# A change to a kernel

A Trainium2 kernel in raw Bass. Each change is traced through the code before it is run; then its result is given, and at the end why.

## The inputs

From the reference program:

~~~python
D_MODEL = 1024
BATCH = 1
SEQ = 512
DEPTH = 1
GRID_W = 64
CTX_LEN = 256
MIX_W = D_MODEL
NA_HEADS = 8
NA_HEAD_DIM = 64
NA_W = NA_HEADS * NA_HEAD_DIM
NA_KH = 8
NA_KW = 16
SGU_GROUPS = 8
SGU_W = MIX_W - NA_W
SGU_GROUP_DIM = SGU_W // SGU_GROUPS
SGU_CHUNK = 128
IN_COLS = 3 * NA_W + 2 * SGU_W
N_GROUPS = 4
EXPERTS_PER_GROUP = 4
N_EXPERTS = N_GROUPS * EXPERTS_PER_GROUP
TOP_K = 2
D_EXPERT = D_MODEL // 2
N_MOD = 6
EPS = 1e-6
DEPTH_2 = 2
D_MIX = D_MODEL
D_CONV = D_MIX // 4
D_LRU = D_MIX // 4
D_ATTN = D_MIX // 2
CONV_KERNEL = 31
LRU_HEADS = 4
LRU_HEAD_DIM = D_LRU // LRU_HEADS
LRU_CONV = 4
LRU_C = 8.0
HEAD_DIM = 64
N_Q_HEADS = D_ATTN // HEAD_DIM
N_KV_HEADS = 2
GQA_REP = N_Q_HEADS // N_KV_HEADS
KV_DIM = N_KV_HEADS * HEAD_DIM
WINDOW = 128
BLOCK = 128
REL_BUCKETS = 32
REL_MAX_DIST = 128
D_FF = 2816
ALPHA = (2.0 * DEPTH_2) ** 0.25
BETA = (8.0 * DEPTH_2) ** -0.25
LN_EPS = 1e-5
D_IN = 2 * D_CONV + 2 * D_LRU + D_ATTN + 2 * KV_DIM
def setup_inputs(seed=0):
    out = dict(first_inputs(seed))
    for name, value in second_inputs(seed + 1).items():
        if name != "x":
            out[name + "_2"] = value
    return out
def setup_inputs(seed=0):
    import zlib
    import numpy as np
    out = dict(_drawn_inputs(seed))
    spreads = {}
    factors = {'q_gain': 8.0,
     'k_gain': 8.0,
     'rpb': 8.0,
     'sgu_ln': 200.0,
     'sgu_b': 200.0,
     'out_gain': 16.587,
     'rg_b': 200.0,
     're_b': 200.0,
     'conv_dw_b_2': 8.0,
     'conv_ln_g_2': 3.138,
     'conv_ln_b_2': 8.0,
     'lru_conv_b_2': 3.857,
     'lru_ba_2': 64.0,
     'lru_bx_2': 31.638,
     'attn_sinks_2': 23.436,
     'rg_w': 2.889,
     're_w': 3.533,
     'w1': 2.746,
     'rel_bias_2': 2.782}
    for name, (base, spread) in spreads.items():
        noise = np.random.default_rng([zlib.crc32(name.encode()), seed]).standard_normal(out[name].shape)
        drawn = base * np.exp(spread * noise) if base else spread * noise
        out[name] = __import__('jax').numpy.asarray(drawn.astype(out[name].dtype))
    for name, factor in factors.items():
        out[name] = (out[name] * factor).astype(out[name].dtype)
    return out
~~~

## The kernel

This version passes the check below. Parts that the changes do not touch are left out, as marked.

~~~python
import concourse.bass as bass
from concourse import mybir
from contextlib import ExitStack
import numpy as np
import math
f32 = mybir.dt.float32
f32r = mybir.dt.float32r
ALU = mybir.AluOpType
ACT = mybir.ActivationFunctionType
AX = mybir.AxisListType
ds = bass.ds
P = 128
SEQ = 512
D = 1024
KC = D // P
TB = SEQ // P
HALF = 512
LAYERS = 2
D_FF = 2816
FC = D_FF // P
# ... lines 21 to 43 left out
GRID = 64
KW = 16
RP = 2 * GRID - 1
NDR = 15
WCOLS = 32
QCOLS = 16
# ... lines 50 to 52 left out
GROUPS, EPG, EXPERTS = 4, 4, 16
D_EXP = 512
MAX_BLOCKS = 23
# ... lines 56 to 59 left out
    def __init__(self, at, pairs=0):
        self.at, self.pairs, self.slot = at, pairs, at % 2
# ... lines 62 to 67 left out
        self.nc, self.A, self.PS = nc, A, PS
        self.rows = nc.dram_tensor("dist_rows", [QH, P, DIST], f32, kind="Internal").ap()
        self.bucket_hot, self.relb = room[0:32, 0, 0:DIST], room[0:32, 0, DIST:DIST + QH]
        self.mask, self.by_dist = room[:, 0, HALF:HALF + DIST], room[:, 1, 0:DIST]
        self.wide = room[0:32, 1, HALF:HALF + P]
        self.loaded, self.widened, self.product, self.ready, self.stored = [sem("dist_" + n) for n in ("loaded", "widened", "product", "ready", "stored")]
# ... lines 74 to 94 left out
def shared(nc, ctx):
    S = Shared()
    sb = lambda n, shape, dt=f32: ctx.enter_context(nc.sbuf_tensor(n, shape, dt))
    sem = lambda n: ctx.enter_context(nc.semaphore(n))
    S.xtok = sb("xtok", [P, TB, D])
    S.xT_hi = sb("xT_hi", [P, KC, SEQ], f32r)
    S.xT_lo = sb("xT_lo", [P, KC, SEQ], f32r)
    S.raw = sb("w_raw", [P, 4, D])
    S.whi = sb("w_part_hi", [P, 2, D], f32r)
    S.wlo = sb("w_part_lo", [P, 2, D], f32r)
    S.ident = sb("identity", [P, P])
    S.PS = ctx.enter_context(nc.psum_tensor("PS", [P, 8, 512], f32))
    S.w_loaded = [sem("w_loaded0"), sem("w_loaded1")]
    S.w_hi, S.w_lo, S.w_used = sem("w_hi_ready"), sem("w_lo_ready"), sem("w_used")
    return S
def first_block(nc, ctx0, S, A, stop=None):
    xtok, xT_hi, xT_lo, raw, whi, wlo, ident, PS = S.xtok, S.xT_hi, S.xT_lo, S.raw, S.whi, S.wlo, S.ident, S.PS
    w_loaded, w_hi, w_lo, w_used = S.w_loaded, S.w_hi, S.w_lo, S.w_used
    ctx = ctx0.enter_context(ExitStack())
    own_sems = []
    def sem(n):
        own_sems.append(nc.alloc_semaphore(n))
        return own_sems[-1]
    def sb(c, n, shape, dt=f32):
        return c.enter_context(nc.sbuf_tensor(n, shape, dt))
# ... lines 120 to 123 left out
    def split_hi(t):
        nc.scalar.wait_ge(w_loaded[t.slot], t.loads())
        if t.plus(-1) > 0:
            nc.scalar.wait_ge(w_used, t.plus(-1))
        nc.scalar.activation(whi[:, t.slot, :], raw[:, t.slot, :], ACT.Copy).then_inc(w_hi, 1)
    def split_lo(t):
        nc.vector.wait_ge(w_hi, t.plus(1))
        nc.vector.tensor_tensor(wlo[:, t.slot, :], raw[:, t.slot, :], whi[:, t.slot, :].bitcast(f32), ALU.subtract).then_inc(w_lo, 1)
    def product(out, a, a_at, b, b_at, first, last):
        nc.tensor.matmul(out, a[0][a_at], b[0][b_at], start=first, stop=False)
        nc.tensor.matmul(out, a[0][a_at], b[1][b_at], start=False, stop=False)
        return nc.tensor.matmul(out, a[1][a_at], b[0][b_at], start=False, stop=last)
# ... lines 136 to 144 left out
    ys = nc.dram_tensor("expert_rows", [MAX_BLOCKS * P, D], f32, kind="Internal").ap()
    xs_rows = nc.dram_tensor("slot_rows", [(MAX_BLOCKS + 1) * P, D], f32, kind="Internal").ap()
    s_in, s_c, s_cb, s_scb = sem("x_loaded"), sem("c_loaded"), sem("c_silu"), sem("c_bcast")
    ADA_LOADS = ((0, 4), (4, 8), (8, 12), (12, 14), (14, 16))
    s_aw = [sem(f"ada_w{k}") for k in range(len(ADA_LOADS))]
    s_brow, s_x = sem("ada_bias_rows"), sem("x_in")
    s_cl, a_hi, a_lo, a_used = sem("c_parts"), sem("ada_hi"), sem("ada_lo"), sem("ada_used")
    s_rows, s_wide, s_out, s_xn = sem("ada_rows"), sem("ada_spread"), sem("ada_out"), sem("x_normed")
# ... lines 153 to 174 left out
    with nc.Block() as block:
# ... lines 176 to 192 left out
        def _(act):
            def rows_out(n):
                act.wait_ge(a_used, KC * (n + 1) - WHOLE)
                nc.scalar.activation(five_rows[0:4, n, :], PS[0:4, rows_bank[n]:rows_bank[n] + 2, :].rearrange("p a n -> p (a n)"), ACT.Copy).then_inc(s_rows, 1)
# ... lines 197 to 303 left out
        kc, of_ctx = i % KC, i // KC
# ... lines 305 to 308 left out
        src, b, s, (hi, _), full = chunk(i)
# ... lines 310 to 315 left out
        nc.scalar.activation(hi, src, ACT.Identity, bias=b, scale=s).then_inc(hi1, 1)
    def modulate_dve(dve, i):
        src, b, s, (hi, lo), full = chunk(i)
# ... lines 319 to 328 left out
    late = ((3, 0.0), (4, 1.0), (5, 0.0), (2, 0.0))
# ... lines 330 to 583 left out
    S.distance_rows = DistanceRows(nc, raw, sem, A, PS)
# ... lines 585 to 600 left out
    with nc.Block() as block:
# ... lines 602 to 736 left out
        def _(dve):
# ... lines 738 to 758 left out
            def finish(u):
                h = u // 2
                dve.wait_ge(a_o, u + 1)
                at = u % 2 * 2
                V.tensor_tensor(ona[:, at:at + 2, h * HD:(h + 1) * HD], PS[:, 6 + u % 2, 0:2 * P].rearrange("p (b d) -> p b d", d=P)[:, :, h % 2 * HD:(h % 2 + 1) * HD],
                                dn[:, u % 4, :].unsqueeze(2).to_broadcast([P, 2, HD]), ALU.mult).then_inc(a_oo, 1)
# ... lines 765 to 797 left out
                    V.tensor_scalar(ug[:, b, :], ug[:, b, :], ssum[:, b:b + 1], None, ALU.mult)
            finish(PAIRS_ - 1)
    s_sr, tr5, hi5, rd5 = [sem("mrg_" + n) for n in ("root", "tr", "hi", "ready")]
    s_late_in = sem("late_rows_loaded")
# ... lines 802 to 807 stand in the diff
            nc.gpsimd.memset(sqb[:, 0:2, :], 0.0).then_inc(s_z2, 1)
            pool.wait_ge(s_z2, 1)
            pool.dma_start(xs_rows.rearrange("(j p) d -> p j d", p=P),
                           sqb[:, 0:2, :].rearrange("p a n -> p (a n)").unsqueeze(1).to_broadcast([P, MAX_BLOCKS + 1, D])).then_inc(s_xsz, 16)
# ... lines 812 to 821 left out
        def _(act):
            def turn(i):
# ... lines 824 to 829 left out
                nc.scalar.activation(xT_hi[:, kc, :], PS[:, 4 + i % 4, :], ACT.Copy, scale=out_gT[:, kc:kc + 1]).then_inc(hi5, 1)
# ... lines 831 to 839 left out
            nc.scalar.activation(ssum[:, 0:TB], ssum[:, 0:TB], ACT.Sqrt, bias=eps6[:, 0:1], scale=1.0 / HALF).then_inc(s_sr, 1)
# ... lines 841 to 851 left out
        def _(dve):
# ... lines 853 to 890 left out
            for b in range(TB):
                dve.wait_ge(s_rows, b + 1)
                residual(b, 1)
        @block.tensor
        def _(pe):
# ... lines 896 to 904 left out
            for n in range(8):
# ... lines 906 to 910 left out
                for b in range(TB):
# ... lines 912 to 914 left out
                    if n == 7:
                        last.then_inc(s_rows, 1)
# ... lines 917 to 931 left out
    moe = ExitStack()
    hf = sb(moe, "h_ffn", [P, TB, D])
    slots = sb(moe, "slots", [P, 2, TB])
    slot_i = sb(moe, "slot_index", [P, 2, TB], mybir.dt.int32)
# ... lines 936 to 941 stand in the diff
    def e_raw(s):
        s %= RAW
        if 4 <= s < 8:
# ... lines 945 to 954 left out
    def part(flat, more, s):
        s %= PART
        return more[:, s, :] if s < 2 else flat[:, s - 2, :]
    e_whi = lambda s: part(flat_hi, whi, s)
    e_wlo = lambda s: part(flat_lo, wlo, s)
    e_hi, e_lo, e_used, e_sc, e_xs, e_xt, e_xh, e_xl, e_sl, e_hd, e_tr, e_hh, e_hl, e_y, e_st, e_all = [
        sem("ex_" + n) for n in ("hi", "lo", "used", "rows_scattered", "rows_loaded", "rows_tr", "rows_hi", "rows_lo", "silu", "hid", "tr",
                                 "hT_hi", "hT_lo", "y", "store", "all_stored")]
    e_half, e_half_hi, e_half_lo = [sem("ex_first_half_" + n) for n in ("tr", "hi", "lo")]
    class At:
        def __init__(self, j, n, back=0, turns=None):
            self.first = isinstance(j, int) and j == back
            self.n = n
            self.slot = n if self.first else FIRST + n
            turns = turns if turns is not None else 0 if self.first else j - (1 + back)
            done = n + 1 if self.first else FIRST + n + 1
            self.done = turns * NT + done
            self.free = turns * NT + (done - PART)
            self.loads = turns * 16 + 16 * (self.slot // RAW + 1)
    def tail(engine):
        near, last = [engine.value_load(plan[0:1, at:at + 1], min_val=EXPERTS - 2, max_val=MAX_BLOCKS) for at in (26, 25)]
        return lambda n: At(None, n, turns=near), lambda n: At(None, n, turns=last), last
    def wait_lo(engine, t):
        engine.wait_ge(e_lo, t.done)
    def expert_lo(t):
        nc.vector.wait_ge(e_hi, t.done)
        nc.vector.tensor_tensor(e_wlo(t.slot), e_raw(t.slot), e_whi(t.slot).bitcast(f32), ALU.subtract).then_inc(e_lo, 1)
    def scatter(i):
        k, b = i // TB, i % TB
        nc.gpsimd.indirect_dma_start(out=xs_rows[:, :], out_offset=bass.IndirectOffsetOnAxis(ap=slot_i[:, k, b:b + 1], axis=0), in_=hf[:, b, :], in_offset=None).then_inc(e_sc, 16)
# ... lines 985 to 992 left out
    lower = sb(rt, "before", [P, P])
    ones = sb(rt, "ones_rt", [P, P])
    first4 = sb(rt, "first4", [P, 4])
    jrow = sb(rt, "block_numbers", [P, P])
    lgT = sb(rt, "logitsT", [20, SEQ])
# ... lines 998 to 1000 left out
    r1 = sb(rt, "r1", [P, 4, TB])
    r16 = sb(rt, "r16", [P, 8, TB, 16])
    unit16 = sb(rt, "ones_row", [P, 16])
    cnt = sb(rt, "counts", [P, 6, 16])
    jk = sb(rt, "slot_constants", [P, 2, 16])
    over = sb(rt, "over", [P, 16, 3])
# ... lines 1007 to 1014 stand in the diff
        sp.dma_start(rbT[0:4, :], A["rg_b"][0].unsqueeze(1)).then_inc(q_ld, 16)
        sp.dma_start(rbT[4:20, :], A["re_b"][0].rearrange("g e -> (g e)").unsqueeze(1)).then_inc(q_ld, 16)
        for n in range(FIRST - 2):
            load_up(sp, n, slice(0, 1), n)
        for n in range(RAW - FIRST):
            load_up(sp, FIRST + n, slice(1, 2), n)
        sp.wait_ge(q_n, TB)
        for n in range(FIRST - 2, FIRST):
            load_up(sp, n, slice(0, 1), n)
        sp.dma_start(gf_row[:, :], late_rows[2, :].partition_broadcast(P)).then_inc(gf_loaded, 16)
    def router_pool(pool):
# ... lines 1026 to 1028 left out
        pool.drain().then_inc(q_x, 1)
        pool.wait_ge(q_slots, 1)
        for i in range(5):
            scatter(i)
    def router_act(act):
        def expert_hi(n):
            t = At(0, n)
            act.wait_ge(e_ld[t.slot % RAW], t.loads)
            nc.scalar.activation(e_whi(t.slot), e_raw(t.slot), ACT.Copy).then_inc(e_hi, 1)
        for kc in range(0, KC, 2):
            act.wait_ge(q_tr, kc + 1)
            nc.scalar.activation(hfT[:, kc, :], PS[:, kc, :], ACT.Copy).then_inc(q_ev, 1)
        for b in range(TB):
            act.wait_ge(q_n, b + 1)
            nc.scalar.activation(hf_hi[:, b, :], hf[:, b, :], ACT.Copy).then_inc(q_hh, 1)
        act.wait_ge(q_lgT, 1)
        nc.scalar.activation(lgT[:, :], PS[0:20, 0, :], ACT.Identity, bias=rbT[:, 0:1]).then_inc(q_lgT_out, 1)
        for n in range(3):
            expert_hi(n)
        act.wait_ge(q_e1, 2)
        nc.scalar.activation(r1[:, 2, :], r1[:, 1, :], ACT.Exp).then_inc(q_e2, 1)
        nc.scalar.activation(r80[:, 5, 0:TB, :], r80[:, 4, 0:TB, :], ACT.Exp).then_inc(q_e2, 1)
        for n in range(3, PART):
            expert_hi(n)
        for h in range(2):
            act.wait_ge(q_in, h + 1)
            nc.scalar.activation(xs_tok[:, h * HALF:(h + 1) * HALF], PS[:, 6 + h, :], ACT.Copy).then_inc(q_xs, 1)
# ... lines 1056 to 1063 left out
        for kc in range(KC):
# ... lines 1065 to 1083 left out
    def router_dve(dve):
        V = nc.vector
        TT, TS, STT = V.tensor_tensor, V.tensor_scalar, V.scalar_tensor_tensor
        dr = dve.drain
# ... lines 1088 to 1099 left out
        for kc in range(1, KC, 2):
# ... lines 1101 to 1112 left out
        top_1, top_2, gap, which = [top[:, k, :] for k in range(4)]
# ... lines 1114 to 1145 left out
        dve.wait_ge(q_rk, 1)
# ... lines 1147 to 1176 left out
        V.tensor_copy(slot_i[:, :, :], slots[:, :, :]).then_inc(q_slots, 1)
        TT(r1[:, 0, :], slots[:, 0, :], slots[:, 1, :], ALU.min)
        dr()
        TT(in_first[:, :, :], jrow[:, :].unsqueeze(1).to_broadcast([P, TB, P]), r1[:, 0, :].unsqueeze(2).to_broadcast([P, TB, P]), ALU.is_equal).then_inc(q_slots, 1)
        TT(bj[:, :, :], cnt[:, 2, :].unsqueeze(1).to_broadcast([P, 24, 16]), jmore[:, 0, :].unsqueeze(2).to_broadcast([P, 24, 16]), ALU.is_le)
        dr()
        V.tensor_reduce(bjf[:, 0:24], bj[:, :, :], AX.X, ALU.add)
        dr()
        STT(bjf[:, 0:24], bjf[:, 0:24], float(EXPERTS - 1), jmore[:, 1, :], ALU.min, ALU.add)
        for at, more in ((24, 0), (25, 1), (26, 2)):
            TS(bjf[:, at:at + 1], cnt[:, 2, 15:16], float(EXPERTS - more), None, ALU.add)
        dr()
# ... lines 1189 to 1194 stand in the diff
        V.tensor_reduce(r1[:, 1, :], r80[:, 5, 0:TB, :], AX.X, ALU.add)
        TS(r1[:, 3, :], r1[:, 2, :], 1.0, None, ALU.add)
        dr()
        TT(r1[:, 3, :], r1[:, 3, :], r1[:, 1, :], ALU.mult)
# ... lines 1199 to 1207 stand in the diff
    KE = D_EXP // P
    sb(ex, "line_pad_rows", [P, 48])
    yb = sb(ex, "y_buf", [P, D])
    xs_hi = sb(ex, "rows_T_hi", [P, KC, P], f32r)
    xs_lo = sb(ex, "rows_T_lo", [P, KC, P], f32r)
    sl = sb(ex, "silu_e", [P, D_EXP])
# ... lines 1214 to 1220 stand in the diff
            sp.dma_start(xs_tok[:, :], xs_rows[ds(j * P, P), :]).then_inc(e_xs, 16)
        for n in range(RAW - FIRST, FIRST):
            wait_lo(sp, At(0, n - RAW + FIRST))
            load_up(sp, FIRST + n, slice(1, 2), n)
        sp.wait_ge(q_plan, 1)
        n_blocks = sp.value_load(plan[0:1, 24:25], min_val=EXPERTS, max_val=MAX_BLOCKS)
        Near, Last, before_last = tail(sp)
# ... lines 1228 to 1230 left out
        for k in range(4):
            wait_lo(sp, At(0, k + 4))
            load_down(sp, FIRST + 8 + k, slice(0, 1), k)
        with sp.Fori(2, n_blocks) as j:
            e = sp.value_load(plan[0:1, ds(j, 1)], min_val=0, max_val=EXPERTS - 1)
            for n in range(8):
                wait_lo(sp, At(j, n, 1))
# ... lines 1238 to 1242 left out
            for k in range(4):
                wait_lo(sp, At(j, 8 + k, 1))
                load_down(sp, FIRST + 8 + k, ds(e, 1), k)
        sp.wait_ge(e_xt, n_blocks)
        rows(n_blocks)
        e = sp.value_load(plan[0:1, ds(n_blocks - 1, 1)], min_val=0, max_val=EXPERTS - 1)
        for k in range(4):
            wait_lo(sp, Near(k))
            load_down(sp, FIRST + k, ds(e, 1), k)
# ... lines 1252 to 1261 stand in the diff
        def rows_T(n, more):
            if more:
                pe.wait_ge(e_xs, 16 * n - 16)
            for kc in range(KC):
                if kc == KC // 2 and not more:
                    last.then_inc(e_half, 1)
                if kc % (KC // 2) == 0 and not more:
                    pe.wait_ge(q_xs, 2 * kc // KC + 1)
                last = nc.tensor.transpose(PS[:, kc // 4, (kc % 4) * P:(kc % 4 + 1) * P], xs_tok[:, kc // 2 * 2 * P:(kc // 2 + 1) * 2 * P].rearrange("t (p k) -> t k p", k=2)[:, kc % 2, :], ident[:, :])
            last.then_inc(e_xt, 1)
        def up(t):
            n = t.n
            wait_lo(pe, t)
            for kk in range(2):
                kc = n % 4 * 2 + kk
                last = product(PS[:, 2 + n // 4, :], XS, (slice(None), kc), (e_whi(t.slot), e_wlo(t.slot)), (slice(None), slice(kk * D_EXP, (kk + 1) * D_EXP)), kc == 0, kc == KC - 1)
            last.then_inc(e_used, 1)
        def down(t, k):
            wait_lo(pe, t)
            for h in range(2):
                last = product(PS[:, 6 + h, :], HT, (slice(None), k), (e_whi(t.slot), e_wlo(t.slot)), (slice(None), slice(h * HALF, (h + 1) * HALF)), k == 0, k == KE - 1)
            last.then_inc(e_used, 1)
        def hidden_T(n):
# ... lines 1285 to 1294 stand in the diff
            up(At(0, n))
            if n == 5:
                rows_T(2, True)
        with pe.Fori(1, n_blocks) as j:
            pe.wait_ge(e_hd, j + 1)
            pe.wait_ge(e_xl, j + 1)
            for n in range(8):
                up(At(j, n))
                if n == 0:
                    hidden_T(j)
                if n == 5:
                    rows_T(j + 2, True)
            pe.wait_ge(e_hl, j)
            pe.wait_ge(e_y, j)
            for k in range(KE):
# ... lines 1310 to 1320 stand in the diff
            act.dma_start(ys[ds(n * P - P, P), :], yb[:, :]).then_inc(e_st, 16)
        def hi(t):
            act.wait_ge(e_ld[t.slot % RAW], t.loads)
            if not (t.first and t.n < PART):
                act.wait_ge(e_used, t.free)
            nc.scalar.activation(e_whi(t.slot), e_raw(t.slot), ACT.Copy).then_inc(e_hi, 1)
        def rows_hi(n):
            act.wait_ge(e_xt, n)
            nc.scalar.activation(xs_hi[:, :, :].rearrange("p k n -> p (k n)"), PS[:, 0:2, :].rearrange("p a n -> p (a n)"), ACT.Copy).then_inc(e_xh, 1)
        def hidden_hi(n):
            act.wait_ge(e_tr, n)
            nc.scalar.activation(hT_hi[:, :, :].rearrange("p k n -> p (k n)"), PS[:, 4, :], ACT.Copy).then_inc(e_hh, 1)
        def silu(n, t):
            act.wait_ge(e_used, t.done)
            act.wait_ge(e_hd, n)
            nc.scalar.activation(sl[:, :], PS[:, 2, :], ACT.Silu).then_inc(e_sl, 1)
        for h in range(2):
            act.wait_ge(*((e_half, 1) if h == 0 else (e_xt, 1)))
            nc.scalar.activation(xs_hi[:, 4 * h:4 * h + 4, :].rearrange("p k n -> p (k n)"), PS[:, h, :], ACT.Copy).then_inc(e_xh if h else e_half_hi, 1)
        act.wait_ge(q_plan, 1)
        n_blocks = act.value_load(plan[0:1, 24:25], min_val=EXPERTS, max_val=MAX_BLOCKS)
        Near, Last, before_last = tail(act)
        for n in range(PART, FIRST):
            hi(At(0, n))
        def turn(j, first):
# ... lines 1346 to 1351 left out
            act.wait_ge(e_used, At(j, 7, 1).done)
# ... lines 1353 to 1358 left out
            if not first:
                send(j - 1)
            silu(j + 1, At(j, 3))
            hi(At(j, 10))
            hi(At(j, 11))
        turn(1, True)
        with act.Fori(2, n_blocks) as j:
            turn(j, False)
        for k in range(4):
# ... lines 1368 to 1379 stand in the diff
        def rows_lo(n):
            dve.wait_ge(e_xh, n)
            V.tensor_tensor(xs_lo[:, :, :].rearrange("p k n -> p (k n)"), PS[:, 0:2, :].rearrange("p a n -> p (a n)"), xs_hi[:, :, :].rearrange("p k n -> p (k n)").bitcast(f32), ALU.subtract).then_inc(e_xl, 1)
        def hidden(n, t):
            dve.wait_ge(e_sl, n)
            dve.wait_ge(e_used, t.done)
            V.tensor_tensor(hid[:, :], sl[:, :], PS[:, 3, :], ALU.mult).then_inc(e_hd, 1)
        def hidden_lo(n):
            dve.wait_ge(e_hh, n)
            V.tensor_tensor(hT_lo[:, :, :].rearrange("p k n -> p (k n)"), PS[:, 4, :], hT_hi[:, :, :].rearrange("p k n -> p (k n)").bitcast(f32), ALU.subtract).then_inc(e_hl, 1)
        def rows_out(n, done):
            dve.wait_ge(e_used, done)
            dve.wait_ge(e_st, 16 * n)
            V.tensor_tensor(yb[:, :], PS[:, 6:8, :].rearrange("p a n -> p (a n)"), gf_row[:, :], ALU.mult).then_inc(e_y, 1)
        V.sem_inc(e_st, 16)
        V.sem_inc(e_y, 1)
        V.sem_inc(e_hd, 1)
# ... lines 1397 to 1404 stand in the diff
        def turn(j, first):
            for n in range(5 if first else 2):
                lo(At(j, n))
            hidden(j, At(j, 7, 1))
            rows_lo(j + 1)
            for n in range(5 if first else 2, 7):
                lo(At(j, n))
# ... lines 1412 to 1417 left out
        with dve.Fori(2, n_blocks) as j:
            turn(j, False)
        lo(Last(0))
        lo(Last(1))
        hidden(n_blocks, Near(7))
        rows_out(before_last, Near(11).done)
# ... lines 1424 to 1433 stand in the diff
    def finish():
        nc.clear_and_free_semaphores(own_sems)
        nc.all_engine_barrier()
    S.finish_first = finish
# ... lines 1438 to 1444 left out
CUT = SEQ // 2
class Part:
    def __init__(self, n, hi, lo, used, free, first=0, turns=0):
        self.n, self.hi, self.lo = n, hi, lo
# ... lines 1449 to 1453 left out
def second_block(nc, ctx, S, A, out):
    xtok, xT_hi, xT_lo, ident, PS = S.xtok, S.xT_hi, S.xT_lo, S.ident, S.PS
    whi, wlo = S.whi, S.wlo
    def sem(n):
        return ctx.enter_context(nc.semaphore(n))
    def sb(c, n, shape, dt=f32):
        return c.enter_context(nc.sbuf_tensor(n, shape, dt))
    flat = lambda t: t.rearrange("p a n -> p (a n)")
# ... lines 1462 to 1468 left out
    def split_hi(t):
        nc.scalar.wait_ge(w_loaded[t.n % 4], t.loads)
        if t.free is not None:
            nc.scalar.wait_ge(w_used, t.free)
        nc.scalar.activation(t.hi, raw[t.n % 4], ACT.Copy).then_inc(w_hi, 1)
    def split_lo(t):
        nc.vector.wait_ge(w_hi, t.made)
        nc.vector.tensor_tensor(t.lo, raw[t.n % 4], t.hi.bitcast(f32), ALU.subtract).then_inc(w_lo, 1)
    def product(out, a, a_at, b, b_at, first, last):
        nc.tensor.matmul(out, a[0][a_at], b[0][b_at], start=first, stop=False, skip_group_check=True)
        nc.tensor.matmul(out, a[0][a_at], b[1][b_at], start=False, stop=False, skip_group_check=True)
        return nc.tensor.matmul(out, a[1][a_at], b[0][b_at], start=False, stop=last, skip_group_check=True)
# ... lines 1481 to 1484 left out
    FIRST = [0, 66, 88, 154, 220, 242]
# ... lines 1486 to 1493 left out
    def ffn_tile(s, k, h=None, tail=None, turns=0):
# ... lines 1495 to 1497 left out
        if k < 2 * UP_HEAD:
            at = FC - 12 + 2 * (k - 2)
# ... lines 1500 to 1558 left out
    def sums(b, h):
        at = xtok[:, b, h * HALF:(h + 1) * HALF]
# ... lines 1561 to 1576 left out
    def ln_finish_dve(dve, s, half, rows_done=None):
        at = slice(2 * half, 2 * half + 2)
# ... lines 1579 to 1592 left out
    def transposes(pe, s, half):
        if s:
            pe.wait_ge(ln_done, 2 * (s - 1) + half + 1)
        else:
            pe.wait_ge(rows_in, 2 * half + 2)
        for kc in (0, 4, 1, 5, 2, 6, 3, 7):
# ... lines 1599 to 1601 left out
    def turn_act(act, s, half, kc):
# ... lines 1603 to 1607 left out
        nc.scalar.activation(xT_hi[:, kc, cols], src, ACT.Copy).then_inc(xT_hi_ready, 1)
    def turn_dve(dve, s, half, kc):
        src, cols = turned(half, kc)
        n = (2 * s + half) * KC
        dve.wait_ge(xT_hi_ready, n + kc + 1)
        nc.vector.tensor_tensor(xT_lo[:, kc, cols], src, xT_hi[:, kc, cols].bitcast(f32), ALU.subtract).then_inc(xT_ready, 1)
    F = {n: sem(f"ffn_{n}") for n in ("silu_done", "sum_done", "h_hi_ready", "h_ready")}
# ... lines 1615 to 1620 stand in the diff
    meanvar = sb(ctx, "ln_meanvar", [P, TB, 2])
    rstd = sb(ctx, "ln_rstd", [P, TB])
    eps = sb(ctx, "ln_eps", [P, 1])
    sinks = sb(ctx, "sinks", [P, QH])
    ones_ch = sb(ctx, "ones_channels", [P, P])
    def ffn(s):
# ... lines 1627 to 1629 left out
        with ExitStack() as c:
            sb(c, f"line_pad{s}", [P, 48])
            h_hi = sb(c, f"h_hi{s}", [P, FC, SEQ], f32r)
            h_lo = sb(c, f"h_lo{s}", [P, FC, SEQ], f32r)
            silu = sb(c, f"silu{s}", [P, 2, SEQ])
            hsum = sb(c, f"hsum{s}", [P, 2, SEQ])
            H = (h_hi, h_lo)
# ... lines 1637 to 1642 stand in the diff
                def __init__(self, q, turns=0):
                    self.q, self.turns = q, turns
                    whole = q >= 2 * UP_HEAD
                    i = q - UP_HEAD if whole else q % UP_HEAD
# ... lines 1647 to 1653 left out
                    self.done = q0 + q + 1 + 2 * turns
            with nc.Block() as block:
                @block.gpsimd
                def _(pool):
                    if s == 0:
# ... lines 1659 to 1665 stand in the diff
                @block.sync
                def _(sp):
                    if s == 0:
                        S.experts_sp(sp, lambda k: load_tile(sp, Unplaced(k), up_src(0, 0, k % 2, k // 2)))
                        for b in range(TB):
                            sp.wait_ge(y_in[b], 32)
# ... lines 1672 to 1680 left out
                    if final:
                        rows = out[0].rearrange("(b p) d -> p b d", p=P)
                        for b in range(TB):
                            sp.wait_ge(rows_final, b + 1)
                            sp.dma_start(rows[:, b, :], xtok[:, b, :]).then_inc(stored, 16)
                        sp.wait_ge(stored, 16 * TB)
                @block.scalar
                def _(act):
                    def unit(w):
                        act.wait_ge(w_used, w.gate)
                        if w.q >= 2:
                            act.wait_ge(f["sum_done"], w.done - 2)
# ... lines 1693 to 1703 stand in the diff
                    else:
                        split_hi(T(2))
                        ln_root_act(act, s - 1, 1)
                        split_hi(T(3))
                    unit(Unit(0))
                    split_hi(T(4))
                    split_hi(T(5))
# ... lines 1711 to 1732 left out
                    else:
# ... lines 1734 to 1737 left out
                        split_hi(ahead.tiles[1])
                @block.vector
                def _(dve):
                    V = nc.vector
                    def unit(w):
                        dve.wait_ge(f["silu_done"], w.done)
                        dve.wait_ge(w_used, w.up)
# ... lines 1745 to 1770 stand in the diff
                        split_lo(T(3))
                        ln_finish_dve(dve, s - 1, 1)
                    unit(Unit(0))
                    split_lo(T(4))
# ... lines 1775 to 1794 left out
                    dve.wait_ge(w_used, T(N_UP + FC // 2 - 1).used)
# ... lines 1796 to 1816 left out
                def _(pe):
                    def unit(w, half=None):
                        for g, t in enumerate(w.tiles):
                            pe.wait_ge(w_lo, t.made)
                            if w.q >= 2:
                                pe.wait_ge(f["sum_done"], w.done - 2)
                            elif w.q == 1 and s:
                                pe.wait_ge(ln_var, 2 * s)
                            for kc in range(KC):
                                if half is not None and g == 0:
                                    pe.wait_ge(xT_ready, (2 * s + half) * KC + kc + 1)
# ... lines 1828 to 1836 stand in the diff
                    unit(Unit(3))
                    unit(Unit(4), 1)
                    for q in range(5, 8):
                        unit(Unit(q))
                    with pe.Fori(0, (FC - UP_HEAD) // 2) as ii:
                        for c2 in range(2):
                            unit(Unit(8 + c2, ii))
                    def down(n, blocks, last_of_second=False):
                        half, kp = n // (FC // 2), n % (FC // 2)
                        t = T(N_UP + n)
                        pe.wait_ge(w_lo, t.made)
                        if half == 0:
                            pe.wait_ge(f["h_ready"], q0 + 2 * kp + UP_HEAD + 2)
                        for b in blocks:
                            for kk in range(2):
                                kc = 2 * kp + kk
                                last = product(PS[:, (0 if half else 4) + b, :], H, (slice(None), kc, slice(b * P, (b + 1) * P)), (t.hi, t.lo),
                                               (slice(None), slice(kk * HALF, (kk + 1) * HALF)), kc == 0, kk == 1 and (last_of_second if blocks == (2, 3) else kp == FC // 2 - 1))
                        last.then_inc(w_used, 1)
# ... lines 1856 to 1871 left out
    def mixer(s):
# ... lines 1873 to 1876 left out
        with ExitStack() as c:
# ... lines 1878 to 1925 left out
            with nc.Block() as block:
# ... lines 1927 to 2070 left out
                def _(dve):
# ... lines 2072 to 2084 left out
                    def gated(half):
                        at = slice(half * CUT, (half + 1) * CUT)
# ... lines 2087 to 2090 left out
                    def tap(k, half=None):
                        at = slice(0, SEQ) if half is None else slice(half * CUT, (half + 1) * CUT)
# ... lines 2093 to 2169 left out
            with nc.Block() as block:
# ... lines 2171 to 2178 left out
                def _(pe):
                    def scores(u):
                        p, at = u % 2, 2 * (u % 2)
# ... lines 2182 to 2419 left out
def constants():
    i = np.arange(P)
    at = np.arange(3 * P)
# ... lines 2423 to 2438 left out
def laid_out(inputs):
# ... lines 2440 to 2450 left out
    qr, qc, kr, kc = np.ogrid[0:NB_ROWS, 0:QCOLS, 0:NB_ROWS, 0:WCOLS]
    def window(b):
        start = np.clip(QCOLS * b + qc - KW // 2, 0, GRID - KW)
        col = W_FROM[b] + kc
        at = np.where((col >= start) & (col < start + KW), GRID - 1 + col - QCOLS * b - qc, RP)
# ... lines 2456 to 2471 left out
def build(nc, A, out):
    with ExitStack() as ctx:
        S = shared(nc, ctx)
# ... lines 2475 to 2487 left out
~~~

## The check

Each version is built for the chip and then run in the instruction-level simulator with its race detector on. The run must end, and the outputs must be finite and agree with the reference within bounds. A version can fail by a data race, a semaphore race, a deadlock, NaN or inf, wrong values, a read of memory that it has not written, or a refusal by the build. The simulator fills memory that was never written with NaN and refuses most reads of bytes that still belong to an earlier tile.

## Change 1, to the kernel above

~~~diff
--- before.py
+++ after.py
@@ -802,6 +802,10 @@
     s_n, s_rows, s_sum = sem("mrg_norm"), sem("mrg_rows_out"), sem("mrg_rows_summed")
     MERGE_ORDER = [4, 5, 6, 7, 0, 1, 2, 3]
     s_z2, s_xsz = sem("zeros_set_again"), sem("slots_cleared")
+    spent = [s_c, s_cb, s_scb, s_brow, s_x, s_cl, a_hi, a_lo, a_used, s_rows, s_wide, s_out]
+    nc.clear_and_free_semaphores(spent)
+    for old in spent:
+        own_sems.remove(old)
     with nc.Block() as block:
         @block.gpsimd
         def _(pool):
@@ -936,6 +940,8 @@
     gates = sb(moe, "gates", [P, 2, TB])
     gf_row = sb(moe, "gf_row", [P, D])
     plan = sb(moe, "plan", [P, 32], mybir.dt.int32)
+    late_slot_i = sb(moe, "slot_index_late", [P, 32], mybir.dt.int32)
+    late = sb(moe, "late_constants", [P, 32])
     RAW, PART, FIRST, NT = 12, 6, 8, 12
     raw_more = sb(moe, "expert_w_raw", [P, RAW - 4, D])
     e_ld = [sem(f"ex_loaded{k}") for k in range(RAW)]
@@ -1007,8 +1013,8 @@
     jmore = sb(rt, "block_constants", [P, 2, 24])
     bj = sb(rt, "by_block", [P, 24, 16])
     bjf = sb(rt, "by_block_sum", [P, 32])
-    q_ld, q_n, q_tr, q_ev, q_ev_v, q_lgT, q_lgT_out, q_lg, q_e1, q_e2, q_m, q_rk, q_x, q_hh, q_slots, q_in, q_xs, q_plan = [sem("rt_" + n) for n in (
-        "loaded", "norm", "tr", "evac", "evac_v", "logitsT", "logitsT_out", "logits", "exp_in", "exp_out", "mask", "rank", "ones_set", "rows_hi", "slots", "first_hot", "first_rows", "plan_set")]
+    q_ld, q_n, q_tr, q_ev, q_ev_v, q_lgT, q_lgT_out, q_lg, q_e1, q_e2, q_m, q_rk, q_x, q_hh, q_slots, q_in, q_xs, q_plan, q_gates = [sem("rt_" + n) for n in (
+        "loaded", "norm", "tr", "evac", "evac_v", "logitsT", "logitsT_out", "logits", "exp_in", "exp_out", "mask", "rank", "ones_set", "rows_hi", "slots", "first_hot", "first_rows", "plan_set", "gates_set")]
     def router_sp(sp):
         for d, n in ((rw[:, :, :], "router_w"), (lower[:, :], "before"), (first4[:, :], "first4"), (jrow[:, :], "jrow")):
             sp.dma_start(d, A[n]).then_inc(q_ld, 16)
@@ -1189,6 +1195,12 @@
         TS(bjf[:, 0:24], bjf[:, 0:24], float(EXPERTS - 1), None, ALU.min)
         dr()
         V.tensor_copy(plan[:, 0:27], bjf[:, 0:27]).then_inc(q_plan, 1)
+        base, late_slot, pos = late[:, 0:1], late[:, 8:12], late[:, 12:16]
+        TS(base, cnt[:, 2, 15:16], float(P), float(P * (EXPERTS - 1)), ALU.mult, ALU.add)
+        TT(late_slot, slots[:, 0, :], slots[:, 1, :], ALU.max)
+        dr()
+        TT(pos, late_slot, base.to_broadcast([P, TB]), ALU.subtract)
+        TT(late[:, 16:24].rearrange("p (k b) -> p k b", k=2), slots[:, :, :], base.unsqueeze(2).to_broadcast([P, 2, TB]), ALU.is_ge)
         for n in range(2):
             expert_lo(At(0, n))
         dve.wait_ge(q_e2, 2)
@@ -1199,9 +1211,8 @@
         dr()
         V.reciprocal(gates[:, 0, :], r1[:, 3, :])
         dr()
-        TT(gates[:, 1, :], gates[:, 0, :], r1[:, 2, :], ALU.mult)
-        for n in range(2, 4):
-            expert_lo(At(0, n))
+        TT(gates[:, 1, :], gates[:, 0, :], r1[:, 2, :], ALU.mult).then_inc(q_gates, 1)
+        expert_lo(At(0, 2))
         dve.wait_ge(gf_loaded, 16)
     rt.close()
     ex = ExitStack()
@@ -1214,7 +1225,10 @@
     hid = sb(ex, "hidden_e", [P, D_EXP])
     hT_hi = sb(ex, "hidden_T_hi", [P, KE, P], f32r)
     hT_lo = sb(ex, "hidden_T_lo", [P, KE, P], f32r)
+    in_last = sb(ex, "last_slots_hot", [P, TB, P])
+    in_lastT = sb(ex, "last_slots_hotT", [P, SEQ], f32r)
     XS, HT = (xs_hi, xs_lo), (hT_hi, hT_lo)
+    l_hot, l_tr, l_hotT = sem("last_hot"), sem("last_hot_turned"), sem("last_hot_ready")
     def experts_sp(sp, first_tile):
         router_sp(sp)
         def rows(j):
@@ -1252,10 +1266,27 @@
         for k in range(4):
             wait_lo(sp, Near(8 + (k + 2) % 4))
             first_tile(k)
+        sp.wait_ge(e_st, 16 * n_blocks)
+        sp.sem_inc(e_all, 1)
     def experts_pool(pool):
         router_pool(pool)
         for i in range(5, 2 * TB):
             scatter(i)
+        G = nc.gpsimd
+        g_last = late[:, 4:8]
+        is_late, shift = (late[:, at:at + 8].rearrange("p (k b) -> p k b", k=2) for at in (16, 24))
+        pool.wait_ge(q_gates, 1)
+        G.tensor_tensor(shift, r1[:, 0, :].unsqueeze(1).to_broadcast([P, 2, TB]), slots[:, :, :], ALU.subtract)
+        pool.drain()
+        G.tensor_tensor(shift, shift, is_late, ALU.mult)
+        G.tensor_tensor(is_late, is_late, gates[:, :, :], ALU.mult)
+        pool.drain()
+        G.tensor_tensor(shift, shift, slots[:, :, :], ALU.add)
+        G.tensor_tensor(g_last, is_late[:, 0, :], is_late[:, 1, :], ALU.add)
+        G.tensor_tensor(gates[:, :, :], gates[:, :, :], is_late, ALU.subtract)
+        pool.drain()
+        G.tensor_copy(late_slot_i[:, 0:2 * TB], late[:, 24:32])
+        pool.drain()
         pool.wait_ge(e_all, 1)
     def experts_pe(pe):
         router_pe(pe)
@@ -1285,10 +1316,10 @@
             for k in range(KE):
                 last = nc.tensor.transpose(PS[:, 4, k * P:(k + 1) * P], hid[:, k * P:(k + 1) * P], ident[:, :])
             last.then_inc(e_tr, 1)
-        rows_T(1, False)
         pe.wait_ge(q_plan, 1)
         n_blocks = pe.value_load(plan[0:1, 24:25], min_val=EXPERTS, max_val=MAX_BLOCKS)
         Near, Last, before_last = tail(pe)
+        rows_T(1, False)
         for n in range(FIRST):
             if n in (0, 2):
                 pe.wait_ge(*((e_half_lo, 1) if n == 0 else (e_xl, 1)))
@@ -1310,11 +1341,20 @@
                 down(At(j, 8 + k), k)
         pe.wait_ge(e_hd, n_blocks + 1)
         hidden_T(n_blocks)
+        pe.wait_ge(l_hot, 1)
+        for b in range(TB):
+            last = nc.tensor.transpose(PS[:, 5, b * P:(b + 1) * P], in_last[:, b, :], ident[:, :])
+        last.then_inc(l_tr, 1)
         pe.wait_ge(e_hl, n_blocks)
         pe.wait_ge(e_y, n_blocks)
-        for k in range(KE):
-            down(Last(k), k)
-    def experts_act(act, first_tiles):
+        for h in range(2):
+            for k in range(KE):
+                t = Last(k)
+                if h == 0:
+                    wait_lo(pe, t)
+                last = product(PS[:, 6 + h, :], HT, (slice(None), k), (e_whi(t.slot), e_wlo(t.slot)), (slice(None), slice(h * HALF, (h + 1) * HALF)), k == 0, k == KE - 1)
+            last.then_inc(e_used, KE // 2)
+    def experts_act(act):
         router_act(act)
         def send(n):
             act.wait_ge(e_y, n + 1)
@@ -1368,12 +1408,10 @@
             hi(Last(k))
         hidden_hi(n_blocks)
         send(before_last)
+        act.wait_ge(l_tr, 1)
+        nc.scalar.activation(in_lastT[:, :], PS[:, 5, :], ACT.Copy).then_inc(l_hotT, 1)
         act.wait_ge(e_used, Near(11).done)
-        first_tiles()
-        send(n_blocks)
-        act.wait_ge(e_st, 16 * n_blocks + 16)
-        act.sem_inc(e_all, 1)
-    def experts_dve(dve, first_tiles):
+    def experts_dve(dve):
         router_dve(dve)
         V = nc.vector
         lo = expert_lo
@@ -1397,8 +1435,10 @@
         for h in range(2):
             dve.wait_ge(*((e_half_hi, 1) if h == 0 else (e_xh, 1)))
             V.tensor_tensor(xs_lo[:, 4 * h:4 * h + 4, :].rearrange("p k n -> p (k n)"), PS[:, h, :], xs_hi[:, 4 * h:4 * h + 4, :].rearrange("p k n -> p (k n)").bitcast(f32), ALU.subtract).then_inc(e_xl if h else e_half_lo, 1)
-        for n in range(4, FIRST):
+        for n in range(3, FIRST):
             lo(At(0, n))
+        dve.wait_ge(q_in, 2)
+        V.tensor_tensor(in_last[:, :, :], jrow[:, :].unsqueeze(1).to_broadcast([P, TB, P]), late[:, 12:16].unsqueeze(2).to_broadcast([P, TB, P]), ALU.is_equal).then_inc(l_hot, 1)
         dve.wait_ge(q_plan, 1)
         n_blocks = dve.value_load(plan[0:1, 24:25], min_val=EXPERTS, max_val=MAX_BLOCKS)
         Near, Last, before_last = tail(dve)
@@ -1424,10 +1464,9 @@
         hidden_lo(n_blocks)
         lo(Last(2))
         lo(Last(3))
-        dve.wait_ge(e_used, Near(11).done)
-        first_tiles()
-        rows_out(n_blocks, Last(3).done)
-    S.ys, S.slot_i, S.gates = ys, slot_i, gates
+        return Near(11).done, [Last(2 * h + 1).done for h in range(2)]
+    S.ys, S.slot_i, S.gates, S.g_last, S.gf_row = ys, late_slot_i, gates, late[:, 4:8], gf_row
+    S.e_used, S.in_lastT, S.in_lastT_ready, S.last_rows = e_used, in_lastT, l_hotT, (sl, hid)
     S.experts_sp, S.experts_pool, S.experts_pe, S.experts_act, S.experts_dve = experts_sp, experts_pool, experts_pe, experts_act, experts_dve
     for memory in (ex, moe, ctx):
         memory.close()
@@ -1615,6 +1654,7 @@
     rows_final, stored = sem("rows_final"), sem("stored")
     y_in = [sem(f"y_rows{b}") for b in range(TB)]
     rows_in, consts_set = sem("rows_added"), sem("constants_set")
+    last_y, last_y_hi, last_y_ready, last_added = [sem("last_rows_" + n) for n in ("out", "hi", "ready", "spread")]
     g_row = sb(ctx, "ln_g_row", [P, D])
     b_row = sb(ctx, "ln_b_row", [P, D])
     stats = sb(ctx, "ln_stats", [P, TB, 2, 6])
@@ -1637,6 +1677,7 @@
             tail_hi = sb(c, f"tail_hi{s}", [P, 2, D], f32r)
             tail_lo = sb(c, f"tail_lo{s}", [P, 2, D], f32r)
             T = lambda k, turns=0: ffn_tile(s, k, H, (tail_hi, tail_lo), turns)
+            y_hi, y_lo = ([h_hi[:, at + h, :] for h in range(2)] for at in (FC - 4, FC - 2))
             y_rows = [flat(t).bitcast(f32) for t in (h_lo[:, FC - 4:FC - 2, :], h_lo[:, FC - 2:, :])] + [flat(silu[:, :, :]), flat(hsum[:, :, :])] + [
                 t[:, k, :].bitcast(f32) for t in (tail_hi, tail_lo) for k in range(2)]
             class Unit:
@@ -1659,7 +1700,7 @@
                         S.experts_pool(pool)
                         for b in range(TB):
                             for k in range(2):
-                                nc.gpsimd.indirect_dma_start(out=y_rows[2 * b + k], out_offset=None, in_=S.ys[:, :], in_offset=bass.IndirectOffsetOnAxis(ap=S.slot_i[:, k, b:b + 1], axis=0)).then_inc(y_in[b], 16)
+                                nc.gpsimd.indirect_dma_start(out=y_rows[2 * b + k], out_offset=None, in_=S.ys[:, :], in_offset=bass.IndirectOffsetOnAxis(ap=S.slot_i[:, k * TB + b:k * TB + b + 1], axis=0)).then_inc(y_in[b], 16)
                         nc.gpsimd.memset(eps[:, :], LN_EPS)
                         nc.gpsimd.memset(ones_ch[:, :], 1.0 / 256.0)
                         pool.drain().then_inc(consts_set, 1)
@@ -1693,11 +1734,14 @@
                         nc.scalar.activation(silu[:, w.two, 0:w.width], PS[:, 2 * w.two, 0:w.width], ACT.Silu).then_inc(f["silu_done"], 1)
                         act.wait_ge(f["sum_done"], w.done)
                         nc.scalar.activation(h_hi[:, ds(w.i, 1), w.cols], hsum[:, w.two:w.two + 1, 0:w.width], ACT.Copy).then_inc(f["h_hi_ready"], 1)
-                    def first_tiles():
-                        for k in range(4):
-                            split_hi(T(k))
                     if s == 0:
-                        S.experts_act(act, first_tiles)
+                        S.experts_act(act)
+                        split_hi(T(0))
+                        split_hi(T(1))
+                        for h in range(2):
+                            act.wait_ge(last_y, h + 1)
+                            nc.scalar.activation(y_hi[h], S.last_rows[h][:, :], ACT.Copy).then_inc(last_y_hi, 1)
+                            split_hi(T(2 + h))
                         for kc in range(KC):
                             turn_act(act, 0, 0, kc)
                         act.wait_ge(consts_set, 1)
@@ -1745,26 +1789,42 @@
                         V.scalar_tensor_tensor(hsum[:, w.two, 0:w.width], silu[:, w.two, 0:w.width], 0.5, PS[:, 2 * w.two + 1, 0:w.width], ALU.mult, ALU.mult).then_inc(f["sum_done"], 1)
                         dve.wait_ge(f["h_hi_ready"], w.done)
                         V.tensor_tensor(h_lo[:, ds(w.i, 1), w.cols], hsum[:, w.two:w.two + 1, 0:w.width], h_hi[:, ds(w.i, 1), w.cols].bitcast(f32), ALU.subtract).then_inc(f["h_ready"], 1)
-                    def first_tiles():
-                        for k in range(2):
-                            split_lo(T(k))
                     def added(b):
                         dve.wait_ge(y_in[b], 32)
                         for k in range(2):
                             last = V.scalar_tensor_tensor(xtok[:, b, :], y_rows[2 * b + k], S.gates[:, k, b:b + 1], xtok[:, b, :], ALU.mult, ALU.add)
-                            if k == 0:
-                                dve.drain()
-                        last.then_inc(rows_in, 1)
+                            dve.drain()
+                    def added_last(b):
+                        dve.wait_ge(last_added, b + 1)
+                        at = (2 * b) % 8
+                        V.scalar_tensor_tensor(xtok[:, b, :], flat(PS[:, at:at + 2, :]), S.g_last[:, b:b + 1], xtok[:, b, :], ALU.mult, ALU.add).then_inc(rows_in, 1)
+                    def last_rows(h):
+                        dve.wait_ge(S.e_used, half_done[h])
+                        V.tensor_tensor(S.last_rows[h][:, :], PS[:, 6 + h, :], S.gf_row[:, h * HALF:(h + 1) * HALF], ALU.mult).then_inc(last_y, 1)
+                    def last_rows_lo(h):
+                        dve.wait_ge(last_y_hi, h + 1)
+                        V.tensor_tensor(y_lo[h], S.last_rows[h][:, :], y_hi[h].bitcast(f32), ALU.subtract).then_inc(last_y_ready, 1)
                     if s == 0:
-                        S.experts_dve(dve, first_tiles)
+                        ring_done, half_done = S.experts_dve(dve)
+                        last_rows(0)
+                        dve.wait_ge(S.e_used, ring_done)
+                        split_lo(T(0))
+                        last_rows_lo(0)
+                        last_rows(1)
+                        added(0)
+                        last_rows_lo(1)
+                        added(1)
+                        added_last(0)
+                        added_last(1)
+                        split_lo(T(1))
+                        for kc in range(KC):
+                            turn_dve(dve, 0, 0, kc)
                         split_lo(T(2))
                         split_lo(T(3))
-                        added(0)
-                        added(1)
-                        for kc in range(KC):
-                            turn_dve(dve, 0, 0, kc)
                         added(2)
                         added(3)
+                        added_last(2)
+                        added_last(3)
                     else:
                         ln_sums_dve(dve, 1)
                         split_lo(T(2))
@@ -1828,9 +1888,23 @@
                                 last = product(PS[:, 2 * w.two + g, 0:w.width], (t.hi, t.lo), (slice(None), slice(kc * P, (kc + 1) * P)), XT, (slice(None), kc, w.cols), kc == 0, kc == KC - 1)
                             last.then_inc(w_used, 1)
                     if s == 0:
+                        def spread(b, h):
+                            pe.wait_ge(last_y_ready, h + 1)
+                            for part in (y_hi, y_lo):
+                                last = nc.tensor.matmul(PS[:, (2 * b + h) % 8, :], S.in_lastT[:, b * P:(b + 1) * P], part[h], start=part is y_hi, stop=part is y_lo, skip_group_check=True)
+                            if h:
+                                last.then_inc(last_added, 1)
                         S.experts_pe(pe)
+                        pe.wait_ge(S.in_lastT_ready, 1)
+                        for h in range(2):
+                            spread(0, h)
+                            spread(1, h)
                         transposes(pe, 0, 0)
                     unit(Unit(0), 0)
+                    if s == 0:
+                        for b in (2, 3):
+                            spread(b, 0)
+                            spread(b, 1)
                     unit(Unit(1))
                     transposes(pe, s, 1)
                     unit(Unit(2))
~~~

### Trace

1. The hunks, in order.
- Before the merge block, twelve semaphores go into `spent`. They are cleared, freed and removed from `own_sems`.
- `late_slot_i` and `late` are added in `moe`, and `q_gates` is added.
- `router_dve` computes `base`, `late_slot`, `pos` and the late flags. It increments `q_gates`, and one early `expert_lo` moves later.
- `in_last`, `in_lastT`, `l_hot`, `l_tr` and `l_hotT` are added.
- SP now waits `e_st` and increments `e_all`. Pool adjusts gates and slots.
- PE moves `rows_T(1, False)`, transposes `in_last` into bank 5, and runs the last down product by halves.
- ACT copies bank 5 and drops the last `send`. DVE builds `in_last` and drops the last `rows_out`.
- The second block gets four semaphores, `y_hi`/`y_lo`, `spread`, `added_last` and a new DVE order.

2. The semaphore hunk. The first context line above the addition reads `s_n, s_rows, s_sum = sem("mrg_norm"), sem("mrg_rows_out"), sem("mrg_rows_summed")`. The addition follows it: `spent = [s_c, s_cb, s_scb, s_brow, s_x, s_cl, a_hi, a_lo, a_used, s_rows, s_wide, s_out]`. Does `s_rows` still mean "ada_rows"? No: it was rebound three lines earlier, so the list holds "mrg_rows_out". The finished "ada_rows" semaphore stays in `own_sems`.

3. Is "mrg_rows_out" used after the free? The merge block comes directly after. PE does `if n == 7: last.then_inc(s_rows, 1)` once for each of four b, and DVE does `dve.wait_ge(s_rows, b + 1)` for b = 0..3, then `residual(b, 1)`. A freed semaphore is therefore counted up to 4 in this block. It starts at 0, and no printed line clears it afterwards. It is also gone from `own_sems`, so `finish` clears that number only if a later owner holds it.

4. Who gets the number next? After the merge block come `e_ld` (12), the sixteen `ex_` semaphores, three `first_half`, nineteen `rt_` and three `last_` ones, over fifty allocations. Freeing twelve is useful only if they are handed out again. The order of the free list is not shown. A compute semaphore that takes the number starts at 4: on `e_hi`, for example, `wait_ge(e_hi, t.done)` with done = 1 would on a chip pass before ACT wrote the part. On `e_ld[k]` the first wait for 16 would there need only 12 of the increments; the Trainium skill's DMA page says the semaphore must be 0 at first DMA use, and that intermediate values say nothing about which bytes landed.

5. Is the clear itself ordered? `finish` does `nc.clear_and_free_semaphores(own_sems)` and then `nc.all_engine_barrier()`. The new code has no barrier between the clear and `with nc.Block() as block:`. Whether the block entry has one is not printed. For the eleven truly old names, the next increments come in later blocks. For `s_rows`, PE increments and DVE waits sit in the very next block, with no printed edge from the clearing engine. Both the clear and the reuse point at the same name.

6. `late` rebinding: `late = ((3, 0.0), ...)` served earlier blocks, whose bodies have already been traced. The printed later uses are the tensor, so no clash is visible.

7. Router arithmetic. With c = `cnt[:, 2, 15]`, the block count is c + 16 and base is 128c + 1920 = 128(n_blocks − 1), the first row of the last block. `pos` is the larger slot minus base. A token's two experts differ and the last block has one expert, so at most one slot is late. `shift` sends that one to the smaller slot. The drain before `pos` covers `base` and `late_slot`; flags at 16:24 are separate columns. The arithmetic is right.

8. Pool reads `r1[:, 0, :]` after `q_gates`. `r1` belongs to `rt`, and `rt.close()` lets the `ex` tensors take those bytes. Could ACT or DVE write `xs_hi`, `xs_lo` or `in_last` over it while Pool is still scattering? Nothing orders those writes after Pool's read. Whether the addresses meet depends on the tiles in lines 985 to 992 and 998 to 1000, which are left out. DVE's late read of `jrow` for `in_last` has the same exposure. This stays a possible data race, unplaced.

9. Pool's chain is drained between each result and the step that reads it, its operands are SBUF, and each is partition-local. The adjusted `gates` is read by DVE only after `y_in`, which follows Pool's gathers.

10. Store count: DVE starts `e_st` at 16, and the blocks sent are 1..n_blocks − 1, giving 16·n_blocks. SP waits for exactly that, then increments `e_all`. Pool's gathers no longer need the last block.

11. Moved `expert_lo`: the router does 0, 1, 2 and the experts do 3..7, in order. SP's wait for part 3 closes after DVE finishes `xs_lo`, which needs `q_xs`, PE and ACT's copies into `xs_hi`. PE's `q_plan` wait closes because that increment precedes these. No cycle.

12. Last product: each half increments `e_used` by 2, reaching Last(1).done and Last(3).done, which match `half_done`. At h = 0 all four parts are awaited; h = 1 reuses them. The bank 5 transposes follow `l_hot`, and `up` uses banks 2 and 3 only.

13. `spread`: b = 0 uses banks 0, 1; b = 1 uses 2, 3; b = 2 uses 4, 5; b = 3 uses 6, 7. Banks 6 and 7 are rewritten after unit 0, whose `xT_ready` waits imply the earlier rows were read. `transposes(pe, 0, 0)` waits `rows_in` 2, after `added_last(0)` and `added_last(1)`; half 1 waits 4. `y_hi` and `y_lo` lie in `h_hi`, apart from `y_rows` in `h_lo`. The `w_hi` order 0, 1, 2, 3 matches the `split_lo` order.

14. Wait cycle there: DVE's `last_rows(0)` feeds ACT, which feeds `last_rows_lo(0)`; `added(0)` waits for Pool, which needs SP and the stores, none of them behind DVE. It runs through.

15. Weighing. The expert tail and the spread look sound. Step 8 is possible only under an unseen layout. Steps 2 to 5 hold on the printed lines: a live semaphore is cleared and freed immediately before use, leaves its block at 4, and its number is open to a later owner. The forecast is a semaphore race, with a data race from `r1` or an early wait as the nearest alternative.

Verdict before the run: it fails with a semaphore race (chance of passing: 17 in 100).

### Result

The version failed with a semaphore race.

~~~text
SemaphoreRace: PE (I-3102) increments semaphore 172:mrg_rows_out from 0 to 1 but is not ordered after Pool (I-2695), which cleared it: on hardware the increment may land before that and be discarded.
~~~

## Trying a fix

Steps 2, 3 and 5 found it: `s_rows` in `spent` is already 172:mrg_rows_out. Pool's clear (I-2695) and PE's `last.then_inc(s_rows, 1)` (I-3102, 0 to 1) have no order between them. Freeing must precede the rebinding, and a barrier must separate clearing from reuse.

~~~diff
--- before.py
+++ after.py
@@ -800,11 +800,12 @@
     s_sr, tr5, hi5, rd5 = [sem("mrg_" + n) for n in ("root", "tr", "hi", "ready")]
     s_late_in = sem("late_rows_loaded")
+    spent = [s_c, s_cb, s_scb, s_brow, s_x, s_cl, a_hi, a_lo, a_used, s_rows, s_wide, s_out]
+    nc.clear_and_free_semaphores(spent)
+    nc.all_engine_barrier()
+    for old in spent:
+        own_sems.remove(old)
     s_n, s_rows, s_sum = sem("mrg_norm"), sem("mrg_rows_out"), sem("mrg_rows_summed")
     MERGE_ORDER = [4, 5, 6, 7, 0, 1, 2, 3]
     s_z2, s_xsz = sem("zeros_set_again"), sem("slots_cleared")
-    spent = [s_c, s_cb, s_scb, s_brow, s_x, s_cl, a_hi, a_lo, a_used, s_rows, s_wide, s_out]
-    nc.clear_and_free_semaphores(spent)
-    for old in spent:
-        own_sems.remove(old)
     with nc.Block() as block:
         @block.gpsimd
~~~

All twelve entries now name finished semaphores, and `mrg_rows_out` stays in `own_sems`. The barrier orders Pool's clear before any increment, including those on numbers handed out again to the merge block. Its own risk is small if no left-out merge line still uses a spent name. The larger risk is a fault hidden so far, such as the `r1` layout exposure of step 8 or the tensors kept alive past their `close()`. Chance of passing: 70 in 100.

The patched version passed the check.

The run confirms the cure: no race or value error was left in it; it was not run on a chip. The cause's "Freeing must precede the rebinding" is too strong: `s_rows` could instead leave `spent`. So is "a barrier must separate clearing from reuse": any wait that orders the increment after the clear would do. Moving and barrier were tested only together. "All twelve entries now name finished semaphores" rests partly on left-out lines. No other printed place needs mending.

## Why change 1 failed

The rule, that an increment must be ordered after a clear, comes from the message; the rebinding comes from the code. Before the change no printed line cleared these names ahead of the merge block, and `finish` puts `nc.all_engine_barrier()` after its clear.

A chip could be harmed too: by the message the increment may be discarded, after which the count could stop at 3 and DVE's wait for 4 would likely never end (not run).

The trace in hindsight. The forecast was right, by the true cause. Steps 2 and 3 decided it; step 5 named the missing order that the message reports. Recounts agree: 12 + 16 + 3 + 19 + 3 = 53 semaphores are allocated later in the groups that step 4 lists, four increments reach 4, and 16 + 16(n_blocks − 1) gives SP's 16·n_blocks.

The result settles step 5's doubt whether block entry orders the clear: it does not. Step 4 rested on an unseen free list, step 8 on unseen layout. The patched version keeps step 8's read of `r1` on Pool and passes, so no race was found there in that run.

To carry over. When a change clears or frees semaphores through Python names, look up the last binding of each name before that line, and check that every later increment or wait on that object is ordered after the clear, for example by a barrier or another wait.
